# A change to a kernel

A Trainium2 kernel in raw Bass. Each change is traced through the code before it is run; then its result is given, and at the end why.

## The inputs

From the reference program:

~~~python
D_MODEL = 1024
BATCH = 1
SEQ = 1024
DEPTH = 1
DEC_BATCH = 8
DEC_SEQ = 4
PAST_LEN = 2048
PAGE_SIZE = 128
HEAD_DIM = 64
N_HEADS = 8
N_KV_HEADS = 2
GROUP = N_HEADS // N_KV_HEADS
ATTN_WIDTH = N_HEADS * HEAD_DIM
KV_WIDTH = N_KV_HEADS * HEAD_DIM
CMP_BLOCK = 64
CMP_HIDDEN = 128
SEL_BLOCK = CMP_BLOCK
N_SEL = 16
WINDOW = 512
WIN_QBLOCK = 128
SEL_QBLOCK = 64
ROT_DIM = HEAD_DIM // 4
ROPE_THETA = 500000.0
RNN_WIDTH = D_MODEL - ATTN_WIDTH
RNN_BLOCKS = 8
RNN_BLOCK_W = RNN_WIDTH // RNN_BLOCKS
CONV_W = 4
LRU_C = 8.0
D_FF = ((8 * D_MODEL + 3 * 256 - 1) // (3 * 256)) * 256
IN_COLS = 2 * RNN_WIDTH + ATTN_WIDTH + 6 * KV_WIDTH + 3 * N_HEADS
ATTN_SCALE = HEAD_DIM ** -0.5
EPS = 1e-6
NEG_INF = -1e30
FORCE_SCORE = 1e4
kernel_name = 'hymba_rglru_nsa_adaln_step'
~~~

The reference program's inputs, by name, type and shape:

~~~text
x_prompt: float32 [1, 1024, 1024]
x_sample: float32 [8, 4, 1024]
cache_cmp_kv: float32 [1, 160, 128, 2, 2, 64]
cache_sel_kv: float32 [1, 160, 128, 2, 2, 64]
state_win_kv: float32 [1, 8, 512, 2, 2, 64]
state_conv: float32 [1, 8, 3, 512]
state_lru_h: float32 [1, 8, 512]
page_table: int32 [8, 16]
c_prompt: float32 [1, 1024]
c_sample: float32 [8, 1024]
ln1_g: float32 [1, 1024]
ln2_g: float32 [1, 1024]
w_ada: float32 [1, 1024, 6144]
b_ada: float32 [1, 6144]
w_in: float32 [1, 1024, 2328]
conv_w: float32 [1, 4, 512]
conv_b: float32 [1, 512]
lru_wa: float32 [1, 8, 64, 64]
lru_ba: float32 [1, 512]
lru_wx: float32 [1, 8, 64, 64]
lru_bx: float32 [1, 512]
lru_lambda: float32 [1, 512]
cmp_pe: float32 [1, 2, 64, 64]
cmp_w1: float32 [1, 2, 64, 64, 128]
cmp_w2: float32 [1, 2, 128, 64]
gn_rnn: float32 [1, 512]
gn_attn: float32 [1, 512]
w_out: float32 [1, 1024, 1024]
w_gate: float32 [1, 1024, 2816]
w_up: float32 [1, 1024, 2816]
w_down: float32 [1, 2816, 1024]
final_g: float32 [1024]
~~~

## The kernel

This version passes the check below. Parts that the changes do not touch are left out, as marked.

~~~python
import math
from contextlib import ExitStack
import numpy as np
import concourse.bass as bass
from concourse import mybir
F32 = mybir.dt.float32
F32R = mybir.dt.float32r
I32 = mybir.dt.int32
ALU = mybir.AluOpType
ACT = mybir.ActivationFunctionType
AX = mybir.AxisListType.X
ds = bass.ds
P = 128
D_MODEL = 1024
SEQ = 1024
DEC_BATCH = 8
DEC_SEQ = 4
# ... lines 18 to 20 left out
HEAD_DIM = 64
N_HEADS = 8
N_KV = 2
GROUP = N_HEADS // N_KV
ATTN_WIDTH = N_HEADS * HEAD_DIM
KV_WIDTH = N_KV * HEAD_DIM
# ... lines 27 to 41 left out
KD = D_MODEL // P
RS = DEC_BATCH * DEC_SEQ
ROWS = SEQ + RS
TILES = SEQ // P
NG = 3
GR = ROWS // NG
KR = RNN_WIDTH // P
KA = ATTN_WIDTH // P
KF = D_FF // P
COND = 1 + DEC_BATCH
# ... lines 52 to 56 left out
NBS = PAST_LEN // BLOCK
SG = DEC_BATCH // 4
BT = DEC_BATCH // SG
# ... lines 60 to 64 left out
ROWF = L_CHUNK * 2 * KV_WIDTH
NFREE = N_SEL - 3
NCAND = NBS - 2
# ... lines 68 to 74 left out
N_VEC = _at
class Steps:
    def __init__(self, eng, sem):
        self.eng, self.sem, self.base, self.n = eng, sem, 0, 0
    def done(self, ins):
        ins.then_inc(self.sem, 1)
        self.n += 1
    def fence(self):
        self.eng.wait_ge(self.sem, self.base + self.n)
    def then(self, ins):
        self.done(ins)
        self.fence()
    def enter(self, i, per):
        self.start, self.per = self.base + self.n, per
        self.base, self.n = self.start + i * per, 0
    def leave(self, trips):
        assert self.n == self.per, (self.n, self.per)
        self.base, self.n = self.start + trips * self.per, 0
def bcast(ap, axis, n):
    v = ap.unsqueeze(axis)
    shape = list(v.shape)
    shape[axis] = n
    return v.to_broadcast(shape)
# ... lines 98 to 105 left out
    ct, st = np.ones((P, ROWS), f), np.zeros((P, ROWS), f)
# ... lines 107 to 131 left out
        own = (col[None, :] // DEC_SEQ == (g * BT + rb)[:, None]) & (col[None, :] % DEC_SEQ <= rs[:, None])
# ... lines 133 to 145 left out
        self.psum = stack.enter_context(nc.psum_tensor("banks", [P, 8 * 512], F32))
        self.ps = [self.psum[:, j * 512:(j + 1) * 512] for j in range(8)]
    def sems(self, names):
        made = [self.nc.alloc_semaphore(name=n) for n in names.split()]
        self.made += made
        return made
# ... lines 152 to 155 left out
def sb(nc, stack, name, shape, dt=F32):
    return stack.enter_context(nc.sbuf_tensor(name, shape, dt))
# ... lines 158 to 170 left out
    nc, ps, d = k.nc, k.ps, k.dram
# ... lines 172 to 303 left out
    nc, ps = k.nc, k.ps
    g_of, factors, shifts, ones, eps = adaln
    sq_ready, sq_used0, sq_used1, summed, root_ready, stepped, scaled, done_a = k.sems(
        " ".join(f"{tag}_{n}" for n in "sq_ready sq_used0 sq_used1 summed root_ready stepped scaled done_a".split()))
# ... lines 308 to 310 left out
        sq = [sb(nc, st, f"{tag}_sq{p}", [P, ROWS]) for p in range(2)]
# ... lines 312 to 375 left out
def split_hi(act, hi, raw):
    return act.activation(hi, raw, ACT.Copy)
# ... lines 378 to 385 left out
        self.raw = [space[:, q * n * P:(q + 1) * n * P].rearrange("p (k n) -> p k n", k=n) for q in range(2)]
        self.loaded = k.sems(f"{tag}_loaded0 {tag}_loaded1")
# ... lines 388 to 392 left out
    nc, ps = k.nc, k.ps
# ... lines 394 to 396 left out
    hi_done, lo_done, used, x_hi_done, x_lo_done, taken0, taken1, stepped = k.sems(
        " ".join(f"{tag}_{n}" for n in names.split()))
    raw, loaded, taken = first.raw, first.loaded, [taken0, taken1]
# ... lines 400 to 455 left out
            def lo(i, n):
                dve.wait_ge(hi_done, i * BODY + n + 1)
                split_lo(dve, w_lo[n % 2][:, :, :], raw[n % 2], w_hi[n % 2][:, :, :]).then_inc(lo_done, 1)
# ... lines 459 to 491 left out
def rg_lru(k, z_in, z_gate, vec, state, mods, cT, ident):
    nc, ps, d = k.nc, k.ps, k.dram
# ... lines 494 to 502 left out
    V = {n: vec[:, a:b] for n, (a, b) in VEC.items()}
    LAST = 3 + 3 * DEC_BATCH + 1 + DEC_BATCH
    with ExitStack() as st:
# ... lines 506 to 577 left out
        def _(act):
# ... lines 579 to 587 left out
            for c in range(KR):
                for j, (dst, b) in enumerate(((r4, "lru_ba"), (i4, "lru_bx"))):
                    act.wait_ge(summed, 2 * c + j + 1)
                    for g in range(NG):
                        r = act.activation(dst[:, c, g * GR:(g + 1) * GR], ps[NG * j + g][:, 0:GR], ACT.Sigmoid,
                                           bias=V[b][:, c:c + 1])
# ... lines 594 to 678 left out
def keys_and_values(k, hT, qT, qR, z_gate, gn_rnn, kvn, kT, gates, q_plain, q_rot, k_new, v_new, gate_rows, ident, ones, eps,
                    kv_stored, cmp_stored, scratch_stored):
    nc, ps, d = k.nc, k.ps, k.dram
# ... lines 682 to 686 left out
    T9 = TILES + 1
    with ExitStack() as st:
# ... lines 689 to 700 left out
        def rows_of(t):
            return min(P, ROWS - t * P)
# ... lines 703 to 814 left out
        def _(dve):
# ... lines 816 to 835 left out
            for b in range(BT):
                for h in range(N_KV):
                    part = slice(h * HEAD_DIM, (h + 1) * HEAD_DIM)
# ... lines 839 to 879 left out
def compress(k, ck_s, cv_s, ck_p, cv_p, ident, page_rows, space, cmp_stored):
    nc, ps, d = k.nc, k.ps, k.dram
    (w1_loaded0, w1_loaded1, rows_loaded00, rows_loaded01, rows_loaded10, rows_loaded11, p_loaded0, p_loaded1, multiplied,
     turned, copied_v, copied_a, zero_set, all_summed, bias_ready, hid_ready, w2_loaded, w2_clear, out_summed,
     out_taken) = k.sems(
# ... lines 885 to 898 left out
    with ExitStack() as st:
        w1 = [sb(nc, st, f"w1_{p}", [P, 2, LP, CMP_HIDDEN]) for p in range(2)]
        rows = [[space[:, (2 * g + p) * ROWF:(2 * g + p + 1) * ROWF] for p in range(2)] for g in range(SG)]
# ... lines 902 to 904 left out
        bias = sb(nc, st, "cmp_bias", [P, 2])
# ... lines 906 to 1050 left out
def prompt_attention(k, qT, qR, kvn, kT, gates, ck_p, cv_p, attn, ident, kv_stored, scratch_stored,
                     gate_rows, gates_loaded, space):
    nc, ps, psum, d = k.nc, k.ps, k.psum, k.dram
# ... lines 1054 to 1067 left out
    with ExitStack() as st:
# ... lines 1069 to 1081 left out
        own = [slice(h * HEAD_DIM, (h + 1) * HEAD_DIM) for h in range(N_KV)]
# ... lines 1083 to 1196 left out
        def _(act):
            for h in range(N_KV):
                split_hi(act, KS[h][own[h], :, :], kT[own[h], :, 0:SEQ]).then_inc(k_hi_done, 1)
            with act.Fori(0, KA) as i:
                def exp(u):
# ... lines 1202 to 1209 left out
                    act.activation(probs[u % 2][:, 0:n], psum[:, place[u]:place[u] + n], ACT.Exp,
                                   bias=nmax[:, u % 4:u % 4 + 1], accum_out=den[:, u % 4:u % 4 + 1]).then_inc(probs_ready, 1)
                def copy(u):
                    act.wait_ge(turned0, i * U + u + 1)
                    if u >= 2:
                        act.wait_ge(out_summed, i * U + u - 1)
                    n = min(len(tiles_of[u]), 4) * P
                    act.activation(pT[u % 2][:, 0:n], ps[4][:, 0:n], ACT.Copy).then_inc(copied0, 1)
# ... lines 1218 to 1228 left out
        def _(dve):
# ... lines 1230 to 1242 left out
            with dve.Fori(0, KA) as i:
# ... lines 1244 to 1251 left out
                def copy(u):
                    if second[u]:
                        dve.wait_ge(turned1, i * C1 + upto[u])
                        if u >= 2:
                            dve.wait_ge(out_summed, i * U + u - 1)
                        n = len(tiles_of[u]) * P
                        dve.tensor_copy(pT[u % 2][:, 512:n], ps[5][:, 0:n - 512]).then_inc(copied1, 1)
# ... lines 1259 to 1309 left out
                for u in range(2, U + 3):
                    if u < U:
                        top(u)
                    if u < U + 2:
                        copy(u - 2)
                    if u >= 3:
# ... lines 1316 to 1330 stand in the diff
    TURNS = [("cmp", 0, 0, False), ("win", 0, 4, False), ("win", 4, 1, True)] + [
        ("sel", 4 * j, 4, False) for j in range(4)] + [("sel", 16, 1, True)]
# ... lines 1333 to 1335 left out
    BANK = [0, 1, 4, 5, 0]
    MISC = 4
    runs = d["cache_sel_kv"][0].rearrange("a (r t) c h d -> (a r) (t c h d)", t=TP)
# ... lines 1339 to 1345 stand in the diff
        pT = [score_space[:, NS + NW + j * 4 * P:NS + NW + (j + 1) * 4 * P].rearrange("p (t n) -> p t n", t=4)
              for j in range(2)]
        zero = sb(nc, st, "s_zero", [P, QR])
        mask_new = sb(nc, st, "mask_new", [P, SG, RS])
        at = NS + NW + 2 * 4 * P
        mask_win = score_space[:, at:at + WP * P]
        square = NCAND * NCAND
# ... lines 1353 to 1359 stand in the diff
        stat = sb(nc, st, "s_stat", [P, 3, 3])
        block = st.enter_context(nc.Block())
        rows_of = {"cmp": cmp_g, "win": win, "sel": sel}
# ... lines 1363 to 1367 left out
        def _(sp):
# ... lines 1369 to 1374 stand in the diff
                for b in range(BT):
                    sp.dma_start(wkv[:, b, :, :], d["state_win_kv"][0, g * BT + b].rearrange("(p t) c h d -> p t (c h d)", p=P)
                                 ).then_inc(win_loaded, 16)
            load_window(0)
# ... lines 1379 to 1384 stand in the diff
                for b in range(BT):
                    for h in range(N_KV):
                        src = d["attn_scratch"][g, h * DEC_SEQ * GROUP:(h + 1) * DEC_SEQ * GROUP, b,
                                                h * HEAD_DIM:(h + 1) * HEAD_DIM].rearrange("(s q) n -> s q n", q=GROUP)
# ... lines 1389 to 1395 stand in the diff
            for g in range(SG):
                for b in range(BT):
# ... lines 1398 to 1400 left out
                    pool.indirect_dma_start(kv[:, b, :, :].rearrange("p t n -> p (t n)"), None, runs,
                                            bass.IndirectOffsetOnAxis(ap=page_parts[:, n:n + 1], axis=0)).then_inc(kv_loaded[b], 16)
            for b in range(BT):
                pool.wait_ge(kv_loaded[b], 16 * SG)
        @block.tensor
        def _(pe):
            pe.wait_ge(consts_set, 1)
            pe.wait_ge(masks_loaded, 64)
            for g in range(SG):
# ... lines 1410 to 1434 left out
                def score(w):
# ... lines 1436 to 1438 left out
                    if b == 0:
                        if g or c == CH - 1:
                            pe.wait_ge(chunk_taken, g * CH + (c == CH - 1))
                        if c == 2:
# ... lines 1443 to 1449 stand in the diff
                    n = g * NT + j
# ... lines 1451 to 1461 left out
                def pv(j):
                    br, tile, count, new = TURNS[j]
# ... lines 1464 to 1518 left out
        def copy_k(eng, copy, count, g, w):
            n = g * UN + w
# ... lines 1521 to 1527 stand in the diff
            eng.wait_ge(p_turned, n + 1)
            if j in SLOTTED and g * NU + SLOTTED.index(j) >= 2:
                eng.wait_ge(p_used, g * NU + SLOTTED.index(j) - 1)
            if j not in SLOTTED:
                copy(sel[:, tile * P:(tile + c) * P], ps[4 + n % 2]).then_inc(count, 1)
            elif br == "cmp" or new:
                copy(pT[n % 2][0:RS, 0, :], ps[4 + n % 2][0:RS, 0:P]).then_inc(count, 1)
            else:
                copy(pT[n % 2][:, :, :], ps[4 + n % 2].rearrange("p (a n) -> p a n", a=4)).then_inc(count, 1)
        @block.scalar
# ... lines 1538 to 1543 stand in the diff
                    act.activation(rows, rows, ACT.Exp, bias=stat[:, j, 0:1], scale=SCALE, accum_out=stat[:, j, 1:2]
# ... lines 1545 to 1552 left out
                for j in range(NT):
                    if j % 2:
                        copy_p(act, copy, p_copied_a, g, j)
# ... lines 1556 to 1561 stand in the diff
                def take_misc(m, op):
# ... lines 1563 to 1565 left out
                def top(j, rows):
                    s.then(dve.tensor_reduce(stat[:, j, 0:1], rows, AX, ALU.max))
                    dve.tensor_scalar(stat[:, j, 0:1], stat[:, j, 0:1], -SCALE, None, ALU.mult).then_inc(exp_ready, 1)
                def weight(j, gate, rows, dst):
                    s.then(dve.reciprocal(stat[:, j, 2:3], stat[:, j, 1:2]))
                    if j == 0:
                        dve.tensor_scalar(cmp_[:, :], cmp_[:, :], stat[:, j, 2:3], None, ALU.mult).then_inc(cmp_norm, 1)
# ... lines 1573 to 1625 left out
                dve.wait_ge(out_done, g + 1)
# ... lines 1627 to 1632 stand in the diff
HB = KF // HALVES
# ... lines 1634 to 1639 stand in the diff
    n = min(P, GR - j * P)
    cut = max(0, min(n, SEQ - r0))
    parts = []
    if cut:
        parts.append((0, cut, flat[0][r0:r0 + cut, :]))
# ... lines 1645 to 1660 stand in the diff
    loaded, y_stored = [loaded0, loaded1], [y_stored0, y_stored1]
# ... lines 1662 to 1694 stand in the diff
        m_lo = [spare, low]
        h_hi, h_lo = placed("ff_h_hi", s_base, 2 * KR * ROWS, KD), low
        hid_hi, hid_lo = placed("hid_hi", h_base, 0, KF), placed("hid_lo", s_base, 0, KF)
        at = 2 * KR * ROWS + KD * GR
        silu = [streams_flat[:, at + p * GR:at + (p + 1) * GR] for p in range(2)]
        gain_row = streams_flat[:, at + 2 * GR:at + 2 * GR + ATTN_WIDTH]
        acc_mid = [h_flat[:, KF * GR + p * GR:KF * GR + (p + 1) * GR] for p in range(2)]
        y_pair = nc.alloc_sbuf_tensor_at("y_pair", [P, 2, D_MODEL], F32, offset=spare_base)
        y = [y_pair[:, 0, :], y_pair[:, 1, :],
             h_f[:, :, :].rearrange("p k n -> p (k n)")[:, 0:D_MODEL]]
# ... lines 1705 to 1730 stand in the diff
                    for p in range(2):
                        sp.wait_ge(lo_done, i * 2 + b0 + p + 1)
                        for j in range(2):
                            sp.dma_start(raw[p][:, j * KD:(j + 1) * KD, :], up_views[j][:, :, ds(i * (2 * P) + p * P, P)]
                                         ).then_inc(loaded[p], 16)
                b0 += UP
                with sp.Fori(0, KD // 2) as i:
                    for n in range(2 * HALVES):
                        sp.wait_ge(lo_done, i * (2 * HALVES) + b0 + n + 1)
# ... lines 1740 to 1752 left out
            sp.wait_ge(win_copied, 16)
        @block.tensor
# ... lines 1755 to 1761 stand in the diff
            def out(n):
                g = n // OUT_BLOCKS
                pe.wait_ge(lo_done, n + 3)
# ... lines 1765 to 1774 stand in the diff
                pe.matmul(ps[N3_BANK[g]][:, 0:GR], lhsT=ones[:, :], rhs=acc_mid[g % 2], start=True, stop=True).then_inc(n3_summed, 1)
            def sum_out(bank):
                for j in range(YT):
                    m = pe.matmul(bank[:, 2 * j:2 * j + 2], lhsT=acc_out[:, j * P:(j + 1) * P], rhs=ones[:, 0:2],
# ... lines 1779 to 1802 left out
            def down(i, g, n):
                p, h = n // HALVES, n % HALVES
                pe.wait_ge(lo_done, i * (2 * HALVES) + LEAD + g * FF_BLOCKS + UP + n + 3)
                if h == 0:
                    pe.wait_ge(x_out, i * 2 + g * KD + p + 1)
# ... lines 1808 to 1811 left out
                m.then_inc(used, 1)
# ... lines 1813 to 1837 stand in the diff
            for g in range(NG):
# ... lines 1839 to 1884 left out
            pe.wait_ge(x_out, g * KD + KD + 1)
            pe.wait_ge(last_acc, 1)
            sum_out(ps[0])
# ... lines 1888 to 1916 stand in the diff
                    act.wait_ge(h_scaled, g * KD)
                act.activation(rstd3[:, :], ps[N3_BANK[g]][:, 0:GR], ACT.Sqrt, bias=eps[:, 0:1], scale=1.0 / D_MODEL
# ... lines 1919 to 1937 left out
            def up(i, g, off, last):
                b0, u0 = LEAD + g * FF_BLOCKS + 2 * off, g * UP + 2 * off
                for p in range(2):
                    hi(i, 2, b0 + p + 1, HB if last and p else 2 * KD)
                    act.wait_ge(gate_summed, i * 2 + u0 + p + 1)
                    act.wait_ge(hid_lo_done, i * 2 + u0 + p + 1)
                    act.activation(silu[p], ps[2 * (1 - p)][:, 0:GR], ACT.Silu).then_inc(silu_done, 1)
                    act.wait_ge(mixed, i * 2 + u0 + p + 3)
                    split_hi(act, hid_hi[:, ds(i * 2 + (2 * off + p), 1), :], silu[p].unsqueeze(1)).then_inc(hid_hi_done, 1)
            def down(i, g, n, last):
# ... lines 1948 to 1975 stand in the diff
                act.wait_ge(h_scaled, c + 1)
                act.activation(h_f[:, c, :], h_f[:, c, :], ACT.Identity, bias=factor(3)[:, c, 0:1], scale=gain[:, c, 0:1]
# ... lines 1978 to 1982 left out
            for g in range(NG):
                if g:
                    act.wait_ge(used, LEAD + g * FF_BLOCKS + 2)
# ... lines 1986 to 2001 left out
                if g + 1 < NG:
                    act.wait_ge(used, LEAD + g * FF_BLOCKS + UP + 2)
# ... lines 2004 to 2010 left out
            act.activation(rows_rstd[:, 0:1], eps[:, 0:1], ACT.Sqrt, bias=eps[:, 0:1])
            for i in range(KD // 2):
# ... lines 2013 to 2038 stand in the diff
                x0, x1 = g * GR, (g + 1) * GR
                x2 = min(x1, SEQ)
                o = xT[:, ds(at, 1), x0:x2].rearrange("p a n -> p (a n)")
# ... lines 2042 to 2079 left out
            def up(i, g, off, last):
                b0, u0 = LEAD + g * FF_BLOCKS + 2 * off, g * UP + 2 * off
                for p in range(2):
# ... lines 2083 to 2085 left out
                    dve.tensor_tensor(silu[p], silu[p], ps[2 * (1 - p) + 1][:, 0:GR], ALU.mult).then_inc(mixed, 1)
                    dve.wait_ge(hid_hi_done, i * 2 + u0 + p + 1)
                    at = i * 2 + (2 * off + p)
                    split_lo(dve, hid_lo[:, ds(at, 1), :], silu[p].unsqueeze(1), hid_hi[:, ds(at, 1), :]).then_inc(hid_lo_done, 1)
            def down(i, g, n, last):
                b0 = LEAD + g * FF_BLOCKS + UP
                end = last and n == 2 * HALVES - 1
                if not (end and g == NG - 1):
                    lo(i, 2 * HALVES, b0 + n + 1, 2 * KD if end else HB)
                if n % HALVES == HALVES - 1:
# ... lines 2096 to 2126 stand in the diff
            lo(0, 2, 7, 2 * KD)
# ... lines 2128 to 2134 stand in the diff
            dve.wait_ge(n3_rated, 1)
            for c in range(KD):
                dve.tensor_tensor(h_f[:, c, :], xT[:, c, rows_of(0)], rstd3[:, :], ALU.mult).then_inc(h_scaled, 1)
# ... lines 2138 to 2173 left out
            dve.wait_ge(x_out, NG * KD + 2)
            dve.wait_ge(last_squared, 1)
            dve.wait_ge(x_gained, NG * KD - 1)
# ... lines 2177 to 2183 stand in the diff
        @block.gpsimd
        def _(pool):
            s = Steps(pool, pool_stepped)
            def sum_squares(x_of, acc, ready, n0, done):
                for c in range(KD):
                    pool.wait_ge(ready, n0 + c + 1)
                    x = x_of(c)
# ... lines 2191 to 2198 stand in the diff
                        else:
                            s.then(r)
            def scale_rows(g):
# ... lines 2202 to 2204 left out
                for c in range(KD):
                    h = h_f[:, c, :]
                    pool.tensor_tensor(h, xT[:, c, rows_of(g)], rstd3[:, :], ALU.mult).then_inc(h_scaled, 1)
                    pool.wait_ge(h_scaled, g * KD + c + 1)
                    r = pool.tensor_scalar(h[:, 0:x2], h[:, 0:x2], gain[:, c, 0:1], factor(3)[:, c, 0:1], ALU.mult, ALU.add)
                    if x2 < GR:
                        s.done(r)
                        rows = h[:, x2:GR].rearrange("p (b s) -> p b s", b=DEC_BATCH)
# ... lines 2213 to 2221 stand in the diff
            for g in range(NG):
                if g + 1 < NG:
# ... lines 2224 to 2233 left out
                acc = acc_out[:, 0:GR]
                for c in range(KD):
# ... lines 2236 to 2238 left out
                    pool.wait_ge(x_out, g * KD + c + 3)
                    x = xT[:, c, rows_of(g)]
# ... lines 2241 to 2248 stand in the diff
                        else:
                            s.then(r)
                    pool.tensor_scalar(x, x, V["final_g"][:, c:c + 1], None, ALU.mult).then_inc(x_gained, 1)
def hymba_step(nc, dram):
    with ExitStack() as outer:
        k = Ctx(nc, outer, dram)
        ident = sb(nc, outer, "ident_m", [P, P])
        ones = sb(nc, outer, "ones_m", [P, P])
        eps = sb(nc, outer, "eps", [P, 1])
        vec = sb(nc, outer, "vec", [P, N_VEC])
        mods = sb(nc, outer, "mods", [P, 6 * KD, COND])
        state = sb(nc, outer, "state", [P, KR, 4 * DEC_BATCH])
        xT = sb(nc, outer, "xT", [P, KD, ROWS])
        cT = sb(nc, outer, "cT", [P, KD, COND])
        kv_stored, cmp_stored, scratch_stored, gates_loaded, win_copied = k.sems(
# ... lines 2264 to 2267 left out
        V = {n: vec[:, a:b] for n, (a, b) in VEC.items()}
# ... lines 2269 to 2271 left out
        hT = sb(nc, outer, "hT", [P, KD, ROWS])
        h_base = nc.sbuf_base - KD * ROWS * 4
        mixers = ExitStack()
        streams = sb(nc, mixers, "streams", [P, 2 * KR + KA, ROWS])
        s_base = nc.sbuf_base - (2 * KR + KA) * ROWS * 4
        z_in, z_gate, qT = streams[:, 0:KR], streams[:, KR:2 * KR], streams[:, 2 * KR:]
        qR, merged = z_in, streams[:, KR:]
        samp = ExitStack()
        q_plain = sb(nc, samp, "q_plain", [P, DEC_BATCH, P])
        q_rot = sb(nc, samp, "q_rot", [P, DEC_BATCH, P])
        k_new = sb(nc, samp, "k_new", [P, 2, RS])
        v_new = sb(nc, samp, "v_new", [RS, 2, KV_WIDTH])
        gate_rows = sb(nc, samp, "gate_rows", [P, SG, 3])
        page_rows = sb(nc, samp, "page_rows", [P, SG, N_LCH], I32)
        page_parts = sb(nc, samp, "page_parts", [P, DEC_BATCH], I32)
        attn = hT[:, :, :].rearrange("p k r -> p (k r)")[:, 0:(TILES + 1) * ATTN_WIDTH].rearrange(
# ... lines 2288 to 2310 left out
        ck_s = sb(nc, compressed, "ck_s", [P, DEC_BATCH * NBS])
        cv_s = sb(nc, compressed, "cv_s", [NBS, DEC_BATCH, KV_WIDTH])
        ck_p = sb(nc, compressed, "ck_p", [P, NBP])
        cv_p = sb(nc, compressed, "cv_p", [NBP, KV_WIDTH])
        with ExitStack() as inp:
# ... lines 2316 to 2318 left out
            keys_and_values(k, hT, qT, qR, z_gate, V["gn_rnn"], kvn, kT, gates, q_plain, q_rot, k_new, v_new, gate_rows, ident, ones,
                            eps, kv_stored, cmp_stored, scratch_stored)
            compress(k, ck_s, cv_s, ck_p, cv_p, ident, page_rows, hT[:, :, :].rearrange("p k r -> p (k r)"), cmp_stored)
            prompt_attention(k, qT, qR, kvn, kT, gates, ck_p, cv_p, attn, ident, kv_stored, scratch_stored,
# ... lines 2323 to 2334 stand in the diff
        'page_table', 'c_prompt', 'c_sample', 'ln1_g', 'ln2_g', 'w_ada', 'b_ada', 'w_in', 'conv_w', 'conv_b',
        'lru_wa', 'lru_ba', 'lru_wx', 'lru_bx', 'lru_lambda', 'cmp_pe', 'cmp_w1', 'cmp_w2', 'gn_rnn', 'gn_attn',
        'w_out', 'w_gate', 'w_up', 'w_down', 'final_g']
# ... lines 2338 to 2358 left out
~~~

## The check

Each version is built for the chip and then run in the instruction-level simulator with its race detector on. The run must end, and the outputs must be finite and agree with the reference within bounds. A version can fail by a data race, a semaphore race, a deadlock, NaN or inf, wrong values, a read of memory that it has not written, or a refusal by the build. The simulator fills memory that was never written with NaN and refuses most reads of bytes that still belong to an earlier tile.

## Change 1, to the kernel above

~~~diff
--- before.py
+++ after.py
@@ -1316,15 +1316,15 @@
                         merge(u - 3)
                 s.leave(KA)
             dve.wait_ge(merged, KA * U)
-def sample_attention(k, q_plain, q_rot, k_new, v_new, gate_rows, ck_s, cv_s, page_parts, attn, ident, space, win_space,
-                     score_space, gates_loaded):
+def sample_attention(k, q_plain, q_rot, k_new, v_new, gate_rows, ck_s, cv_s, page_parts, attn, ident, eps, space, win_space,
+                     score_space, gates_loaded, out_back, first_loaded):
     nc, ps, d = k.nc, k.ps, k.dram
     (masks_loaded, win_loaded, consts_set, misc_summed, misc_taken, k_turned, k_copied_v, k_copied_a, k_used,
      chunk_taken, exp_ready, exp_done, cmp_norm, probs_scaled, p_turned, p_copied_v, p_copied_a, p_used, kv_used, opened, out_done,
-     out_taken, out_stored, out_back, stepped, *kv_loaded) = k.sems(" ".join("s7_" + n for n in (
+     out_taken, out_stored, gain_loaded, attn_rooted, stepped, act_stepped, *kv_loaded) = k.sems(" ".join("s7_" + n for n in (
          "masks_loaded win_loaded consts_set misc_summed misc_taken k_turned k_copied_v k_copied_a k_used "
          "chunk_taken exp_ready exp_done cmp_norm probs_scaled p_turned p_copied_v p_copied_a p_used kv_used opened out_done "
-         "out_taken out_stored out_back stepped kv_loaded0 kv_loaded1 kv_loaded2 kv_loaded3").split()))
+         "out_taken out_stored gain_loaded attn_rooted stepped act_stepped kv_loaded0 kv_loaded1 kv_loaded2 kv_loaded3").split()))
     NS, NW = PAST_LEN + RS, WINDOW + RS
     CH = 5
     UN = CH * BT
@@ -1339,7 +1339,10 @@
     with ExitStack() as st:
         kv = sb(nc, st, "past_kv", [P, BT, TP, 2 * KV_WIDTH])
         wkv = win_space[:, 0:BT * WP * 2 * KV_WIDTH].rearrange("p (b t n) -> p b t n", b=BT, t=WP)
-        kTs = [sb(nc, st, f"kTs{j}", [P, 512]) for j in range(4)]
+        kT_all = sb(nc, st, "kTs", [P, 4, 512])
+        first_base = nc.sbuf_base - 4 * 512 * 4
+        first_raw = nc.alloc_sbuf_tensor_at("ff_raw0", [P, 2 * KD, P], F32, offset=first_base)
+        kTs = [kT_all[:, j, :] for j in range(4)]
         sel, win = score_space[:, 0:NS], score_space[:, NS:NS + NW]
         cmp_ = sb(nc, st, "cmp_scores", [P, NBS])
         cmp_g = sb(nc, st, "cmp_gated", [P, NBS])
@@ -1353,7 +1356,9 @@
         earlier = space[:, 0:square].rearrange("p (a b) -> p a b", a=NCAND)
         ranks = space[:, square:3 * square].rearrange("p (x a b) -> p x a b", x=2, a=NCAND)
         same = space[:, 3 * square:3 * square + P]
+        gain_row = space[:, 3 * square + P:3 * square + P + ATTN_WIDTH]
         out = space[0:QR, 3 * square + P:3 * square + P + 512]
+        attn_sum = sb(nc, st, "attn_sum", [P, TILES])
         imp = sb(nc, st, "importance", [P, NBS])
         rank = sb(nc, st, "rank", [P, NCAND])
         unselected = sb(nc, st, "unselected", [P, NBS])
@@ -1369,6 +1374,7 @@
             for dst, name in ((mask_new[:, :, :].rearrange("p g n -> p (g n)"), "mask_new"), (mask_win[:, :], "mask_win"),
                               (same, "same_query"), (space[:, 0:square], "earlier")):
                 sp.dma_start(dst, d[name]).then_inc(masks_loaded, 16)
+            sp.dma_start(gain_row, bcast(d["gn_attn"][0], 0, P)).then_inc(gain_loaded, 16)
             def load_window(g):
                 if g:
                     sp.wait_ge(p_used, NU * (g - 1) + 3)
@@ -1379,6 +1385,10 @@
             for g in range(SG):
                 if g + 1 < SG:
                     load_window(g + 1)
+                else:
+                    sp.wait_ge(k_used, SG * UN)
+                    for x in load_out(d, 0, first_raw):
+                        sp.dma_start(*x).then_inc(first_loaded, 16)
                 sp.wait_ge(out_taken, g + 1)
                 sp.dma_start(d["attn_scratch"][g].rearrange("r b n -> r (b n)"), out).then_inc(out_stored, 16)
                 sp.wait_ge(out_stored, 16 * (g + 1))
@@ -1389,7 +1399,6 @@
                         row = (g * BT + b) * DEC_SEQ
                         sp.dma_start(attn[row:row + DEC_SEQ, TILES, h * GROUP * HEAD_DIM:(h + 1) * GROUP * HEAD_DIM].rearrange(
                             "s (q n) -> s q n", q=GROUP), src).then_inc(out_back, 16)
-            sp.wait_ge(out_back, 16 * SG * BT * N_KV)
         @block.gpsimd
         def _(pool):
             pool.memset(zero[:, :], 0.0).then_inc(consts_set, 1)
@@ -1443,7 +1452,7 @@
                             copied(pe, p_copied_v, p_copied_a, g * NT, 0)
                         if c == 3 and g:
                             copied(pe, p_copied_v, p_copied_a, g * NT - 1, 0)
-                    pe.matmul(ps[BANK[c]][:, :], lhsT=q_rot[:, g * BT + b, :], rhs=kTs[n % 4][:, :], start=(b == 0),
+                    pe.matmul(ps[BANK[c]][:, :], lhsT=q_rot[:, g * BT + b, :], rhs=kTs[n % 4], start=(b == 0),
                               stop=(b == BT - 1)).then_inc(k_used, 1)
                 def turn_p(j):
                     br, tile, count, new = TURNS[j]
@@ -1521,7 +1530,7 @@
             eng.wait_ge(k_turned, n + 1)
             if n >= 4:
                 eng.wait_ge(k_used, n - 3)
-            copy(kTs[n % 4][:, :], ps[2 + n % 2]).then_inc(count, 1)
+            copy(kTs[n % 4], ps[2 + n % 2]).then_inc(count, 1)
         def copy_p(eng, copy, count, g, j):
             n = g * NT + j
             br, tile, c, new = TURNS[j]
@@ -1538,6 +1547,14 @@
         def _(act):
             def copy(o, x):
                 return act.activation(o, x, ACT.Copy)
+            s = Steps(act, act_stepped)
+            for t in range(TILES):
+                if t == 4:
+                    s.fence()
+                s.done(act.activation(score_space[:, t % 4 * 512:(t % 4 + 1) * 512], attn[:, t, :], ACT.Square,
+                                      accum_out=attn_sum[:, t:t + 1]))
+            s.fence()
+            act.activation(attn_sum[:, :], attn_sum[:, :], ACT.Sqrt, bias=eps[:, 0:1], scale=1.0 / ATTN_WIDTH).then_inc(attn_rooted, 1)
             for g in range(SG):
                 def exp(j, rows):
                     act.wait_ge(exp_ready, 3 * g + j + 1)
@@ -1556,6 +1573,12 @@
         @block.vector
         def _(dve):
             s = Steps(dve, stepped)
+            dve.wait_ge(attn_rooted, 1)
+            s.then(dve.reciprocal(attn_sum[:, :], attn_sum[:, :]))
+            dve.wait_ge(gain_loaded, 16)
+            for t in range(TILES):
+                s.done(dve.scalar_tensor_tensor(attn[:, t, :], attn[:, t, :], attn_sum[:, t:t + 1], gain_row, ALU.mult, ALU.mult))
+            s.fence()
             dve.wait_ge(masks_loaded, 64)
             dve.wait_ge(gates_loaded, 16 * DEC_BATCH * N_KV)
             for g in range(SG):
@@ -1627,6 +1650,7 @@
                 if g:
                     dve.wait_ge(out_stored, 16 * g)
                 dve.tensor_copy(out, ps[6][0:QR, :]).then_inc(out_taken, 1)
+    return first_base, first_raw
 OUT_BLOCKS = KD // 2
 UP = KF
 HALVES = 2
@@ -1634,6 +1658,9 @@
 FF_BLOCKS = UP + KD * HALVES
 LEAD = NG * OUT_BLOCKS
 YT = 3
+def load_out(d, n, w):
+    view = d["w_out"][0].rearrange("(k p) n -> p k n", p=P)
+    return [(w[:, j * KD:(j + 1) * KD, :], view[:, :, (n % OUT_BLOCKS * 2 + j) * P:(n % OUT_BLOCKS * 2 + j + 1) * P]) for j in range(2)]
 def rows_out(d, g, j):
     flat = d["y_prompt"][0], d["y_sample"].rearrange("b s n -> (b s) n")
     r0 = g * GR + j * P
@@ -1645,16 +1672,17 @@
     if cut < n:
         parts.append((cut, n, flat[1][r0 + cut - SEQ:r0 + n - SEQ, :]))
     return n, parts
-def trunk(k, s_base, h_base, streams_flat, h_flat, attn, z_gate, xT, mods, vec, ident, ones, eps, win_copied):
+def trunk(k, s_base, h_base, first_base, first_raw, loaded0, out_back, streams_flat, h_flat, attn, z_gate, xT, mods, vec, ident, ones, eps,
+          win_copied):
     nc, ps, d = k.nc, k.ps, k.dram
-    (loaded0, loaded1, hi_done, lo_done, used, out_half, gate_summed, silu_done, mixed, hid_hi_done, hid_lo_done) = k.sems(
-        " ".join("s9_" + n for n in ("loaded0 loaded1 hi_done lo_done used out_half gate_summed silu_done mixed hid_hi_done "
+    (loaded1, hi_done, lo_done, used, out_half, gate_summed, silu_done, mixed, hid_hi_done, hid_lo_done) = k.sems(
+        " ".join("s9_" + n for n in ("loaded1 hi_done lo_done used out_half gate_summed silu_done mixed hid_hi_done "
                                      "hid_lo_done").split()))
-    (stat_clear, attn_squared, attn_rooted, gain_loaded, attn_scaled, attn_turned, m_hi_done, m_lo_done, x_mid, x_out,
+    (attn_squared, attn_rooted, gain_loaded, attn_scaled, z_hi_done, z_lo_done, attn_turned, m_hi_done, m_lo_done, x_mid, x_out,
      mid_acc, n3_summed, n3_rooted, n3_rated, h_scaled, h_ready, h_hi_done, h_lo_done, pad_clear, out_acc,
      last_squared, last_acc, x_gained, n4_summed, n4_rooted, n4_rated, y_turned, y_taken_a, y_taken_v, y_stored0, y_stored1, tail_stored,
      stepped, act_stepped, pool_stepped) = k.sems(" ".join("s10_" + n for n in (
-         "stat_clear attn_squared attn_rooted gain_loaded attn_scaled attn_turned m_hi_done m_lo_done x_mid x_out "
+         "attn_squared attn_rooted gain_loaded attn_scaled z_hi_done z_lo_done attn_turned m_hi_done m_lo_done x_mid x_out "
          "mid_acc n3_summed n3_rooted n3_rated h_scaled h_ready h_hi_done h_lo_done pad_clear out_acc "
          "last_squared last_acc x_gained n4_summed n4_rooted n4_rated y_turned y_taken_a y_taken_v y_stored0 y_stored1 tail_stored "
          "stepped act_stepped pool_stepped").split()))
@@ -1662,33 +1690,32 @@
     V = {n: vec[:, a:b] for n, (a, b) in VEC.items()}
     def factor(j):
         return mods[:, j * KD:(j + 1) * KD, :]
-    out_view = d["w_out"][0].rearrange("(k p) n -> p k n", p=P)
     up_views = [d[n][0].rearrange("(k p) n -> p k n", p=P) for n in ("w_gate", "w_up")]
     down_view = d["w_down"][0].rearrange("(k p) n -> p k n", p=P)
     T9 = TILES + 1
     def tile_rows(t):
         return min(P, ROWS - t * P)
-    order = [("z", 0, 0), ("t", 0, 0), ("t", 1, 0), ("t", 2, 0), ("t", 2, 1), ("t", 3, 1), ("z", 0, 1), ("t", 4, 1), ("t", 5, 1),
-             ("t", 5, 2), ("z", 0, 2), ("t", 6, 2), ("t", 7, 2), ("t", 8, 2)]
+    order = [(0, 0), (1, 0), (2, 0), (2, 1), (3, 1), (4, 1), (5, 1), (5, 2), (6, 2), (7, 2), (8, 2)]
     after = {part: n + 1 for n, part in enumerate(order)}
+    CHUNKS = list(range(KR, KD)) + list(range(KR))
     T_BANK = [4, 5, 6, 7, 4, 5, 7, 4, 5]
     N3_BANK = [6, 4, 4]
     with ExitStack() as st:
-        raw = [sb(nc, st, f"ff_raw{p}", [P, 2 * KD, P]) for p in range(2)]
+        raw = [first_raw, sb(nc, st, "ff_raw1", [P, 2 * KD, P])]
         w_hi = [sb(nc, st, f"ff_hi{p}", [P, 2 * KD, P], F32R) for p in range(2)]
         w_lo = [sb(nc, st, f"ff_lo{p}", [P, 2 * KD, P], F32R) for p in range(2)]
         spare = sb(nc, st, "spare_rows", [P, KD, GR], F32R)
         spare_base = nc.sbuf_base - KD * GR * 4
         low = sb(nc, st, "low_rows", [P, KD, GR], F32R)
         h_f = sb(nc, st, "h_rows", [P, KD, GR])
-        sq = [sb(nc, st, f"ff_sq{p}", [P, GR]) for p in range(2)]
+        sq = sb(nc, st, "ff_sq", [P, GR])
         acc_out = sb(nc, st, "acc_out", [P, YT * P])
         rstd3 = sb(nc, st, "rstd3", [P, GR])
         rstd4 = sb(nc, st, "rstd4", [P, YT])
         gain = sb(nc, st, "n3_gain", [P, KD, COND])
-        stat = sb(nc, st, "attn_stat", [P, T9])
-        rows_rstd = sb(nc, st, "attn_rstd", [P, T9])
+        rows_rstd = sb(nc, st, "attn_rstd", [P, 1])
         tmp = sb(nc, st, "ff_tmp", [P, 2, RS])
+        assert nc.sbuf_base <= first_base
         def placed(name, base, at, n):
             return nc.alloc_sbuf_tensor_at(name, [P, n, GR], F32R, offset=base + 4 * at)
         m_hi = [placed("merged_hi0", s_base, 0, KD), placed("merged_hi1", h_base, T9 * ATTN_WIDTH, KD)]
@@ -1705,26 +1732,20 @@
         block = st.enter_context(nc.Block())
         def rows_of(g):
             return slice(g * GR, (g + 1) * GR)
-        def part_rows(part):
-            kind, t, g = part
+        def part_views(part, rows):
+            t, g = part
             a, b = max(t * P, g * GR), min(t * P + tile_rows(t), (g + 1) * GR)
-            return slice(a - t * P, b - t * P), slice(a - g * GR, b - g * GR)
-        def part_views(part, rows):
-            kind, t, g = part
-            if kind == "z":
-                return rows[g % 2][:, 0:KR, :], z_gate[:, :, rows_of(g)]
-            cut, own = part_rows(part)
-            return rows[g % 2][:, KR:KD, own], ps[T_BANK[t]].rearrange("p (c n) -> p c n", c=KA)[:, :, cut]
+            return (rows[g % 2][:, KR:KD, a - g * GR:b - g * GR],
+                    ps[T_BANK[t]].rearrange("p (c n) -> p c n", c=KA)[:, :, a - t * P:b - t * P])
         @block.sync
         def _(sp):
-            sp.dma_start(gain_row, bcast(d["gn_attn"][0], 0, P)).then_inc(gain_loaded, 16)
-            for n in range(LEAD):
+            for n in range(1, LEAD):
                 if n >= 2:
                     sp.wait_ge(lo_done, n + 1)
-                for j in range(2):
-                    sp.dma_start(raw[n % 2][:, j * KD:(j + 1) * KD, :],
-                                 out_view[:, :, (n % OUT_BLOCKS * 2 + j) * P:(n % OUT_BLOCKS * 2 + j + 1) * P]
-                                 ).then_inc(loaded[n % 2], 16)
+                for x in load_out(d, n, raw[n % 2]):
+                    sp.dma_start(*x).then_inc(loaded[n % 2], 16)
+                if n == 1:
+                    sp.dma_start(gain_row, bcast(d["gn_attn"][0], 0, P)).then_inc(gain_loaded, 16)
             for g in range(NG):
                 b0 = LEAD + g * FF_BLOCKS
                 with sp.Fori(0, UP // 2) as i:
@@ -1755,7 +1776,8 @@
         def _(pe):
             def turn(t):
                 n = tile_rows(t)
-                pe.wait_ge(attn_scaled, t + 1)
+                if t == TILES:
+                    pe.wait_ge(attn_scaled, 1)
                 for c in range(KA):
                     m = pe.transpose(ps[T_BANK[t]][:, c * P:c * P + n], attn[0:n, t, c * P:(c + 1) * P], ident[0:n, 0:n])
                 m.then_inc(attn_turned, 1)
@@ -1765,10 +1787,12 @@
                 if n >= 2:
                     pe.wait_ge(x_mid, 2 * (n - 1))
                 for j in range(2):
-                    for c in range(KD):
+                    for c in CHUNKS:
+                        if c == 0 and j == 0:
+                            pe.wait_ge(z_lo_done, g + 1)
                         m = three_passes(pe, ps[2 * ((n + 1) % 2) + j][:, 0:GR], w_hi[n % 2][:, j * KD + c, :],
                                          w_lo[n % 2][:, j * KD + c, :], m_hi[g % 2][:, c, :], m_lo[g % 2][:, c, :],
-                                         c == 0, c == KD - 1)
+                                         c == CHUNKS[0], c == CHUNKS[-1])
                     m.then_inc(used if j else out_half, 1)
             def sum_mid(g):
                 pe.wait_ge(mid_acc, g + 1)
@@ -1813,25 +1837,25 @@
             pe.sem_inc(used, 2)
             for t in range(4):
                 turn(t)
-            pe.wait_ge(m_lo_done, after[("t", 2, 0)])
+            pe.wait_ge(m_lo_done, after[(2, 0)])
             out(0)
             out(1)
             for t in (4, 5):
-                pe.wait_ge(m_lo_done, after[("t", t - 4, 0)])
+                pe.wait_ge(m_lo_done, after[(t - 4, 0)])
                 turn(t)
             out(2)
             out(3)
-            pe.wait_ge(m_lo_done, after[("t", 5, 1)])
+            pe.wait_ge(m_lo_done, after[(5, 1)])
             out(4)
             out(5)
-            pe.wait_ge(m_lo_done, after[("t", 2, 1)])
+            pe.wait_ge(m_lo_done, after[(2, 1)])
             sum_mid(0)
             out(6)
-            pe.wait_ge(m_lo_done, after[("t", 5, 2)])
+            pe.wait_ge(m_lo_done, after[(5, 2)])
             for t in (6, 7, 8):
                 turn(t)
             out(7)
-            pe.wait_ge(m_lo_done, after[("t", 8, 2)])
+            pe.wait_ge(m_lo_done, after[(8, 2)])
             for n in range(8, LEAD):
                 out(n)
             pe.wait_ge(x_mid, 2 * LEAD - 2)
@@ -1888,29 +1912,23 @@
         @block.scalar
         def _(act):
             s = Steps(act, act_stepped)
-            def square_tiles(a, b):
-                for t in range(a, b):
-                    n = tile_rows(t)
-                    if t - a >= 4:
-                        s.fence()
-                    s.done(act.activation(ps[t % 4][0:n, 0:ATTN_WIDTH], attn[0:n, t, :], ACT.Square, accum_out=stat[0:n, t:t + 1]))
-                s.fence()
-                act.activation(rows_rstd[:, a:b], stat[:, a:b], ACT.Sqrt, bias=eps[:, 0:1], scale=1.0 / ATTN_WIDTH
-                               ).then_inc(attn_rooted, 1)
             def hi(i, per, b, n):
                 q = b % 2
                 act.wait_ge(loaded[q], i * (per // 2 * 32) + b // 2 * 32 + 32)
                 act.wait_ge(used, i * per + b + 1)
                 split_hi(act, w_hi[q][:, 0:n, :], raw[q][:, 0:n, :]).then_inc(hi_done, 1)
             def part(p):
-                kind, t, g = p
-                if kind == "t":
-                    act.wait_ge(attn_turned, t + 1)
+                t, g = p
+                act.wait_ge(attn_turned, t + 1)
                 if g == 2:
                     act.wait_ge(used, OUT_BLOCKS + 2)
-                    act.wait_ge(m_lo_done, after[("t", 5, 1)])
+                    act.wait_ge(m_lo_done, after[(5, 1)])
                 dst, src = part_views(p, m_hi)
                 split_hi(act, dst, src).then_inc(m_hi_done, 1)
+            def z_part(g):
+                if g == 2:
+                    act.wait_ge(used, OUT_BLOCKS + 2)
+                split_hi(act, m_hi[g % 2][:, 0:KR, :], z_gate[:, :, rows_of(g)]).then_inc(z_hi_done, 1)
             def root_mid(g):
                 act.wait_ge(n3_summed, g + 1)
                 if g:
@@ -1948,28 +1966,31 @@
                 end = last and n == 2 * HALVES - 1
                 if not (end and g == NG - 1):
                     hi(i, 2 * HALVES, LEAD + g * FF_BLOCKS + UP + n + 1, 2 * KD if end else HB)
-            act.wait_ge(stat_clear, 1)
-            square_tiles(0, 4)
-            square_tiles(4, T9)
-            part(order[0])
             hi(0, 2, 0, 2 * KD)
-            for p in order[1:6]:
+            for p in order[0:4]:
                 part(p)
+            z_part(0)
             hi(0, 2, 1, 2 * KD)
-            part(order[6])
+            part(order[4])
+            z_part(1)
+            act.wait_ge(out_back, 16 * DEC_BATCH * N_KV)
+            act.activation(h_f[0:RS, 0:2, 0:ATTN_WIDTH // 2], attn[0:RS, TILES, :].rearrange("p (a n) -> p a n", a=2), ACT.Square, accum_out=rows_rstd[0:RS, :]).then_inc(attn_squared, 1)
+            act.wait_ge(attn_squared, 1)
+            act.activation(rows_rstd[0:RS, :], rows_rstd[0:RS, :], ACT.Sqrt, bias=eps[0:RS, 0:1], scale=1.0 / ATTN_WIDTH
+                           ).then_inc(attn_rooted, 1)
             hi(0, 2, 2, 2 * KD)
             hi(0, 2, 3, 2 * KD)
-            part(order[7])
-            part(order[8])
+            part(order[5])
+            part(order[6])
             hi(0, 2, 4, 2 * KD)
             hi(0, 2, 5, 2 * KD)
-            part(order[9])
-            part(order[10])
+            part(order[7])
+            z_part(2)
             hi(0, 2, 6, 2 * KD)
             hi(0, 2, 7, 2 * KD)
             root_mid(0)
             hi(0, 2, 8, 2 * KD)
-            for p in order[11:]:
+            for p in order[8:]:
                 part(p)
             hi(0, 2, 9, 2 * KD)
             for c in range(KD):
@@ -2013,26 +2034,19 @@
                 for n in range(2 * HALVES):
                     down(i, g, n, i == KD // 2 - 1)
             act.wait_ge(x_out, NG * KD + 2)
-            act.activation(sq[1][:, :], xT[:, KD - 1, rows_of(g)], ACT.Square).then_inc(last_squared, 1)
+            act.activation(rstd3[:, :], xT[:, KD - 1, rows_of(g)], ACT.Square).then_inc(last_squared, 1)
             root_out(ps[0], g)
             for j in range(YT):
                 take_out(g, j, ps[2 + 2 * j], 2 * YT * NG)
         @block.vector
         def _(dve):
             s = Steps(dve, stepped)
-            def scale_tiles(a, b, n):
-                dve.wait_ge(attn_rooted, n)
-                s.then(dve.reciprocal(rows_rstd[:, a:b], rows_rstd[:, a:b]))
-                for t in range(a, b):
-                    n = tile_rows(t)
-                    dve.scalar_tensor_tensor(attn[0:n, t, :], attn[0:n, t, :], rows_rstd[0:n, t:t + 1], gain_row[0:n, :],
-                                             ALU.mult, ALU.mult).then_inc(attn_scaled, 1)
             def lo(i, per, b, n):
                 q = b % 2
                 dve.wait_ge(hi_done, i * per + b + 1)
                 split_lo(dve, w_lo[q][:, 0:n, :], raw[q][:, 0:n, :], w_hi[q][:, 0:n, :]).then_inc(lo_done, 1)
             def part(p):
-                dve.wait_ge(m_hi_done, max(after[p], after[("t", 2, 1)]) if p == ("t", 2, 0) else after[p])
+                dve.wait_ge(m_hi_done, max(after[p], after[(2, 1)]) if p == (2, 0) else after[p])
                 dst, src = part_views(p, m_lo)
                 split_lo(dve, dst, src, part_views(p, m_hi)[0]).then_inc(m_lo_done, 1)
             def add_rows(g, at, bank, gate, p, ready):
@@ -2096,31 +2110,29 @@
                     p = n // HALVES
                     dve.wait_ge(used, i * (2 * HALVES) + b0 + n + 3)
                     add_rows(g, i * 2 + p, ps[p], factor(5), p, x_out)
-            dve.memset(stat[:, :], 0.0).then_inc(stat_clear, 1)
             for sem in (lo_done, mixed, hid_lo_done, x_out):
                 dve.sem_inc(sem, 2)
+            lo(0, 2, 0, 2 * KD)
+            for p in order[0:5]:
+                part(p)
+            lo(0, 2, 1, 2 * KD)
             s.done(dve.scalar_tensor_tensor(gain[:, :, :], factor(4), 1.0, bcast(V["ln2_g"], 2, COND), ALU.add, ALU.mult))
-            dve.wait_ge(gain_loaded, 16)
-            scale_tiles(0, 4, 1)
-            part(order[0])
-            lo(0, 2, 0, 2 * KD)
-            for p in order[1:6]:
-                part(p)
-            scale_tiles(4, T9, 2)
-            lo(0, 2, 1, 2 * KD)
-            part(order[6])
             take(0)
             lo(0, 2, 2, 2 * KD)
+            dve.wait_ge(attn_rooted, 1)
+            s.then(dve.reciprocal(rows_rstd[0:RS, :], rows_rstd[0:RS, :]))
+            dve.wait_ge(gain_loaded, 16)
+            dve.scalar_tensor_tensor(attn[0:RS, TILES, :], attn[0:RS, TILES, :], rows_rstd[0:RS, :], gain_row[0:RS, :], ALU.mult, ALU.mult
+                                     ).then_inc(attn_scaled, 1)
             take(1)
             lo(0, 2, 3, 2 * KD)
-            part(order[7])
-            part(order[8])
+            part(order[5])
+            part(order[6])
             take(2)
             lo(0, 2, 4, 2 * KD)
             take(3)
             lo(0, 2, 5, 2 * KD)
-            part(order[9])
-            part(order[10])
+            part(order[7])
             take(4)
             lo(0, 2, 6, 2 * KD)
             take(5)
@@ -2128,7 +2140,7 @@
             rate_mid(0)
             take(6)
             lo(0, 2, 8, 2 * KD)
-            for p in order[11:]:
+            for p in order[8:]:
                 part(p)
             take(7)
             lo(0, 2, 9, 2 * KD)
@@ -2177,7 +2189,7 @@
             x = xT[:, c, rows_of(g)]
             dve.tensor_scalar(x, x, V["final_g"][:, c:c + 1], None, ALU.mult).then_inc(x_gained, 1)
             dve.wait_ge(out_acc, NG)
-            dve.tensor_tensor(acc_out[:, 0:GR], acc_out[:, 0:GR], sq[1][:, :], ALU.add).then_inc(last_acc, 1)
+            dve.tensor_tensor(acc_out[:, 0:GR], acc_out[:, 0:GR], rstd3[:, :], ALU.add).then_inc(last_acc, 1)
             rate_out(g)
             for j in range(YT):
                 take_out(g, j, ps[3 + 2 * j], 2 * YT * NG)
@@ -2191,8 +2203,8 @@
                     if c == 0:
                         s.then(pool.tensor_tensor(acc, x, x, ALU.mult))
                     else:
-                        s.then(pool.tensor_tensor(sq[0][:, :], x, x, ALU.mult))
-                        r = pool.tensor_tensor(acc, acc, sq[0][:, :], ALU.add)
+                        s.then(pool.tensor_tensor(sq[:, :], x, x, ALU.mult))
+                        r = pool.tensor_tensor(acc, acc, sq[:, :], ALU.add)
                         if c == KD - 1:
                             s.fence()
                             r.then_inc(done, 1)
@@ -2213,9 +2225,16 @@
                         s.then(pool.tensor_tensor(rows, rows, bcast(gain[:, c, 1:COND], 2, DEC_SEQ), ALU.mult))
                         r = pool.tensor_tensor(rows, rows, bcast(factor(3)[:, c, 1:COND], 2, DEC_SEQ), ALU.add)
                     r.then_inc(h_ready, 1)
+            def z_part(g):
+                pool.wait_ge(z_hi_done, g + 1)
+                pool.tensor_tensor(m_lo[g % 2][:, 0:KR, :], z_gate[:, :, rows_of(g)], m_hi[g % 2][:, 0:KR, :].bitcast(F32), ALU.subtract
+                                   ).then_inc(z_lo_done, 1)
+            z_part(0)
+            z_part(1)
             pool.memset(acc_out[:, :], 0.0).then_inc(pad_clear, 1)
-            for g in range(2):
-                sum_squares(lambda c: xT[:, c, rows_of(g)], acc_mid[g], x_mid, g * KD, mid_acc)
+            sum_squares(lambda c: xT[:, c, rows_of(0)], acc_mid[0], x_mid, 0, mid_acc)
+            z_part(2)
+            sum_squares(lambda c: xT[:, c, rows_of(1)], acc_mid[1], x_mid, KD, mid_acc)
             pool.wait_ge(n3_summed, 1)
             sum_squares(lambda c: xT[:, c, rows_of(2)], acc_mid[0], x_mid, 2 * KD, mid_acc)
             pool.wait_ge(pad_clear, 1)
@@ -2241,8 +2260,8 @@
                     if c == 0:
                         s.then(pool.tensor_tensor(acc, x, x, ALU.mult))
                     else:
-                        s.then(pool.tensor_tensor(sq[0][:, :], x, x, ALU.mult))
-                        r = pool.tensor_tensor(acc, acc, sq[0][:, :], ALU.add)
+                        s.then(pool.tensor_tensor(sq[:, :], x, x, ALU.mult))
+                        r = pool.tensor_tensor(acc, acc, sq[:, :], ALU.add)
                         if c == KD - 1:
                             s.fence()
                             r.then_inc(out_acc, 1)
@@ -2323,12 +2342,14 @@
                              gate_rows, gates_loaded,
                              hT[:, :, :].rearrange("p k r -> p (k r)")[:, (TILES + 1) * ATTN_WIDTH:])
         k.recycle()
-        sample_attention(k, q_plain, q_rot, k_new, v_new, gate_rows, ck_s, cv_s, page_parts, attn, ident,
+        out_back, first_loaded = k.sems("out_back first_loaded")
+        first_base, first_raw = sample_attention(
+                         k, q_plain, q_rot, k_new, v_new, gate_rows, ck_s, cv_s, page_parts, attn, ident, eps,
                          hT[:, :, :].rearrange("p k r -> p (k r)")[:, (TILES + 1) * ATTN_WIDTH:],
-                         qR.rearrange("p k r -> p (k r)"), qT.rearrange("p k r -> p (k r)"), gates_loaded)
+                         qR.rearrange("p k r -> p (k r)"), qT.rearrange("p k r -> p (k r)"), gates_loaded, out_back, first_loaded)
         compressed.close()
         samp.close()
-        trunk(k, s_base, h_base, streams[:, :, :].rearrange("p k r -> p (k r)"), hT[:, :, :].rearrange("p k r -> p (k r)"),
+        trunk(k, s_base, h_base, first_base, first_raw, first_loaded, out_back, streams[:, :, :].rearrange("p k r -> p (k r)"), hT[:, :, :].rearrange("p k r -> p (k r)"),
               attn, z_gate, xT, mods, vec, ident, ones, eps, win_copied)
         mixers.close()
 _INS = ['x_prompt', 'x_sample', 'cache_cmp_kv', 'cache_sel_kv', 'state_win_kv', 'state_conv', 'state_lru_h',
~~~

### Trace

1. The diff in order.
- Signature and semaphores of `sample_attention`: adds `eps`, `out_back`, `first_loaded`; new s7 semaphores `gain_loaded`, `attn_rooted`, `act_stepped`.
- `kTs` becomes one buffer `kT_all`; `first_raw` is aliased onto it.
- `gain_row` in `space`, `attn_sum` (32 bytes), a gain DMA.
- SP preloads w_out block 0 after `k_used`; the final `out_back` wait goes.
- ACT squares prompt tiles 0..7 into `score_space`; DVE scales them.
- `load_out` helper; trunk signature and semaphore lists.
- Trunk `order` loses the "z" parts; `CHUNKS` rotates; `raw[0]` is `first_raw`; `sq` is single; `stat` goes; `rows_rstd` is [P,1]; an assert on `first_base`.
- SP starts at block 1; PE waits are renumbered; `z_part` on ACT and Pool; the sample tile is normalised inside the trunk; `rstd3` replaces `sq[1]`.

2. Semaphore names. The s7 tuple ends `out_stored, gain_loaded, attn_rooted, stepped, act_stepped, *kv_loaded`, and the string has the same order. The trunk lists drop `loaded0` and `stat_clear`, and gain `z_hi_done z_lo_done` after `attn_scaled` in both places. `out_back` and `first_loaded` are created after `k.recycle()`, and no recycle is printed between the two calls. They keep their counts.

3. The alias. `first_base = nc.sbuf_base - 4 * 512 * 4` is the start of `kT_all`, 8192 bytes. `first_raw` is 16*128*4 = 8192 bytes, an exact fit. The name `ff_raw0` is no longer used by the trunk's own allocation.

4. May the preload overwrite live keys? Each score does `.then_inc(k_used, 1)`; UN = 5*4 = 20 and SG = 2, so `sp.wait_ge(k_used, SG * UN)` is 40, the last score. PE reads of all four slots are complete, and each read followed its copy. SP makes this wait in the g = 1 trip before `out_taken` 2; the g = 0 trip has already satisfied the `out_stored` wait of DVE. No cycle.

5. Does the trunk's stack stay below `first_base`, as `assert nc.sbuf_base <= first_base` asks? Counting from the end of `streams`, trunk: raw1 and four weight buffers 5*8192 = 40960; spare, low, h_f 3*11264 = 33792; sq 1408; acc_out 1536; rstd3 1408; rstd4 12; gain 288; rows_rstd 4; tmp 256. Sum 79664. Below `kT_all`: q_plain and q_rot 8192, k_new 256, v_new 1024, gate_rows 24, page_parts 32, ck_s 1024, cv_s 4096, ck_p 64, cv_p 512, and `past_kv` 4*16*256*4 = 65536 (TP = 16, since 128 partitions hold 2048 tokens). Sum 80760 even without `page_rows`. The margin is at least 1096 bytes, enough for a little padding on few tensors. The assert holds.

6. Total space in the sample block grows by `attn_sum`, 32 bytes. Visible outer bytes: 512+512+4+1728+512+33792+288+33792+50688 = 121828; with 80760+8192 that is 210780 of the about 212992 that the Trainium skill leaves after the DMA scratch. Small known sample tensors (cmp_scores 128, cmp_gated 128, zero, mask_new 256, stat 36, imp 128, rank 120, unselected 128) add about 1.1 KiB. `vec` and several lines are left out, so the total cannot be closed; the growth is only 32 bytes.

7. `gain_row` against neighbours. `square` = 900, so it is `space` 2828..3340 of 3840. `out` shares those bytes; it is written by `dve.tensor_copy(out, ...)`, after DVE's `s.fence()` over the scaling. `earlier`, `ranks` and `same` end at 2828. Ordered.

8. ACT squares. Output columns 0..2047 of `score_space` lie within `sel` (2080). Tile 4 reuses tile 0's scratch after `s.fence()` at count 4. The sums are fenced at 8 before Sqrt. A later DVE write into `sel` follows `attn_rooted`; a later ACT write follows the fence; `mask_win` starts beyond 2080+NW. With all 128 rows of tiles 0..7 present, `attn_sum` has no unwritten row, so losing the memset is harmless. DVE waits its reciprocal through `s.then` before using it as a scalar, as the Trainium skill's VectorE page requires for same-engine reads.

9. The out-of-block DMA. `out_back` lands in rows 0..31 of attn tile 8. Its total is 16*2*4*2 = 256, and ACT waits `16 * DEC_BATCH * N_KV` = 256 before the first read. DVE follows by `attn_rooted`, PE by `attn_scaled` 1. `merged_hi1` starts at hT float 4608, just past tile 8, so early z writes do not touch it.

10. Sample normalisation. The square writes `h_f[0:32, 0:2, 0:256]`, 512 elements against the input's 2*256. The accumulator is waited on through `attn_squared`, then Sqrt on 32 rows. DVE reciprocal is fenced; `gain_loaded` 16 follows SP's n = 1 load, which has no wait. Later DVE writes of `h_f` come after its `attn_rooted` wait.

11. Counts in the new `order`: (0,0)=1, (1,0)=2, (2,0)=3, (2,1)=4, (3,1)=5, (4,1)=6, (5,1)=7, (5,2)=8, then 9, 10, 11. ACT emits parts 0..3, 4, 5, 6, 7, 8..10; DVE emits 0..4, 5, 6, 7, 8..10: the same order. PE waits 3 before group 0, 7 before group 1, 11 before group 2. Bank reuse: turns 4 and 5 wait for 1 and 2; turn 8 on bank 5 waits 8. Each covers the bank's last DVE reader.

12. Deadlock trace. ACT `hi(0)` needs `first_loaded` 32, issued earlier. DVE takes lo0, parts 0..4, lo1; ACT supplies parts 0..3, z0, hi1, part 4. PE out(0) needs `lo_done` 3 (2+1) and `z_lo_done` 1; Pool supplies the latter first. Does the wait for `attn_rooted` on DVE after lo2 close a cycle? ACT produces it before `hi(2)`, from DMAs only. Middle: part (5,2) needs `used` 6, meaning out(3), and `m_lo_done` 7; out(3) needs lo3 and take1. DVE reaches part 7 after lo5, whose hi5 also needs `used` 6. PE out(6) needs lo6, after take4. Last: out(8) needs `z_lo_done` 3.

13. Does Pool's `z_part(2)` after the first sum_squares block it? That sum needs `x_mid` 8, from takes 0..3; DVE does take3 before lo5. PE's `sum_mid(0)` needs `mid_acc` 1, which precedes `z_part(2)` in Pool. `z_hi_done` 3 comes from ACT after part 7. No cycle.

14. z hazards. For g = 2, ACT waits `used` OUT_BLOCKS+2 = 6 before overwriting `m_hi[0]`; Pool's write of `m_lo[0]` follows `z_hi_done` 3, so also the end of PE's group 0 reads. Group 2's first z chunk waits `z_lo_done`. `hid_lo` later overwrites z_gate only after PE finished out(11). Pool touches only SBUF: legal. Whether `split_lo` spells the bitcast alike is in left-out lines. `CHUNKS` moves start and stop to chunks 4 and 3; both j use the same pair, so accumulation is whole.

15. Weight buffer 0: SP n = 2 waits `lo_done` 3, lo(0) done. `loaded[0]` then goes 32 to 64 as ACT's `b // 2 * 32 + 32` expects. At the end `rstd3` takes the last square; its Pool readers finished before the feed-forward, and DVE waits `last_squared`.

16. No fault is met on the printed lines. The riskiest access is the preload into `kT_all`'s bytes that survives into the trunk, closed by `k_used` 40 and the 1096-byte margin in the assert. The remaining doubt is unseen allocation and the Pool float32r write. The forecast is a pass.

Verdict before the run: it passes the check (chance of passing: 83 in 100).

### Result

The version passed the check. It also gave the right result on a Trainium2 chip.

## Why change 1 passed

A near version failed with a data race:

~~~text
PsumBankConflict: PSUM bank conflict (core 0): Activation WRITE(banks) and the earlier DVE READ(banks) both use PSUM bank 4, partitions 0-31, and nothing orders them: the earlier instruction is DVE instruction #1299 and engine Activation is only synchronized with DVE instructions through #1297.
Prior Instruction I-10050 : DVE TensorTensor wait:S[s10_m_hi_done]>=1 out=[dt.float32r@spare_rows_set+1408:[[2816, 128], [352, 4], [1, 128]]] in=[dt.float32@banks_set+2048:[[4096, 128], [1, 512]], dt.float32@merged_hi0_6066_set+1408:[[2816, 128], [352, 4], [1, 128]]] op=AluOpType.subtract  update:S[s10_m_lo_done]++1
[cut]
~~~

From that version to this one:

~~~diff
--- before.py
+++ after.py
@@ -1975,5 +1975,5 @@
             z_part(1)
             act.wait_ge(out_back, 16 * DEC_BATCH * N_KV)
-            act.activation(ps[4][0:RS, :], attn[0:RS, TILES, :], ACT.Square, accum_out=rows_rstd[0:RS, :]).then_inc(attn_squared, 1)
+            act.activation(h_f[0:RS, 0:2, 0:ATTN_WIDTH // 2], attn[0:RS, TILES, :].rearrange("p (a n) -> p a n", a=2), ACT.Square, accum_out=rows_rstd[0:RS, :]).then_inc(attn_squared, 1)
             act.wait_ge(attn_squared, 1)
             act.activation(rows_rstd[0:RS, :], rows_rstd[0:RS, :], ACT.Sqrt, bias=eps[0:RS, 0:1], scale=1.0 / ATTN_WIDTH
~~~

The easiest place to break was the scratch output of the sample tile's square, which ACT now issues inside the trunk right after `part(order[4])` and `z_part(1)`. ACT there has waited for the transposes and for `out_back`, but for no `m_lo_done`. The line that keeps it right writes the unwanted squares to SBUF: `act.activation(h_f[0:RS, 0:2, 0:ATTN_WIDTH // 2], ...)`. The next writers of `h_f` come later, DVE's after its `attn_rooted` wait.

The near version wrote them to `ps[4][0:RS, :]`. Bank 4 holds the transposes of tile 0, since `T_BANK = [4, 5, 6, 7, 4, ...]`, and DVE's `split_lo` still reads it. The message names that pair: an Activation write and DVE I-10050, a subtract that waits `s10_m_hi_done` >= 1, reads `banks` from element 2048, which is the start of bank 4, and updates `m_lo_done`; that is `part(order[0])`. ACT was synchronized with DVE only through #1297, and the reader is #1299. The only differing line changes the destination and reshapes the input's view to match it. The rule, from the PSUM page and the message: two engines may not use one bank and quadrant unordered. On the chip such a collision raises an error and mostly gives the colliding reader wrong data; that version's chip run is not shown.

The trace in hindsight. The forecast was right. Step 10 decided it: it closes the square's scratch in `h_f` with "Later DVE writes of `h_f` come after its `attn_rooted` wait", though it never asks what a PSUM scratch would meet; step 11's bank check covers only PE's turns.

Step 5's "The margin is at least 1096 bytes" subtracts correctly (80760 - 79664 = 1096), with its `past_kv` term resting on TP = 16, inferred from 2048 tokens on 128 partitions; the pass settles the assert. False: step 15's "its Pool readers finished before the feed-forward"; `scale_rows(g)` reads `rstd3` for the later groups while the feed-forward of earlier groups runs, and it is ACT's waits for `h_ready` in `split_rows(2)`, up to 24, before the last group's feed-forward, that put the last square after them. Step 13's "`mid_acc` 1, which precedes `z_part(2)` in Pool" holds.

The result settles the doubts over the unseen allocation in step 6 and the Pool float32r write in step 14, and the chip run gave the right result too.

To carry over. When a change adds an activation wanted only for its `accum_out`, check the discarded output as a real write: if it goes to a PSUM bank, find what orders it against every other engine's reads and writes of that bank and quadrant.
